# A change to a kernel

A Trainium2 kernel in Tile for eight cores. Each change is traced through the code before it is run; then its result is given, and at the end why.

## The inputs

From the reference program:

~~~python
D_MODEL = 1024
BATCH = 1
SEQ = 1024
DEPTH = 2
N_MIXERS = 2
N_LAYERS_A = (DEPTH + N_MIXERS - 1) // N_MIXERS
N_LAYERS_B = DEPTH // N_MIXERS
LRU_WIDTH = D_MODEL
LRU_HEADS = 4
LRU_HEAD_DIM = LRU_WIDTH // LRU_HEADS
CONV_WIDTH = 4
LRU_C = 8.0
MIN_RAD = 0.9
MAX_RAD = 0.999
POOL_WINDOWS = (2, 4, 8, 16)
POOL_GROUPS = len(POOL_WINDOWS)
POOL_GROUP_DIM = D_MODEL // POOL_GROUPS
D_FF = 4 * D_MODEL
N_MOD = 6
EPS = 1e-6
kernel_name = "hybrid_rglru_multiscale_pool_adaln"
_drawn_inputs = setup_float32
def setup_float32(seed: int = 0) -> dict:
    key = jax.random.key(0)
    ks = jax.random.split(key, 26)
    f32 = jnp.float32
    nrm = lambda k, shape, s: (jax.random.normal(k, shape, f32) * s)
    d, w, hd, na, nb = D_MODEL, LRU_WIDTH, LRU_HEAD_DIM, N_LAYERS_A, N_LAYERS_B
    rad = jnp.sqrt(jax.random.uniform(ks[15], (na, w), f32, MIN_RAD ** 2, MAX_RAD ** 2))
    return {
        "x": nrm(ks[0], (BATCH, SEQ, d), 1.0),
        "c": nrm(ks[1], (BATCH, d), 1.0),
        "w_mod": nrm(ks[2], (DEPTH, d, N_MOD * d), 0.5 * d ** -0.5),
        "b_mod": nrm(ks[3], (DEPTH, N_MOD * d), 0.02),
        "norm_mix_g": 1.0 + nrm(ks[4], (DEPTH, d), 0.05),
        "norm_ffn_g": 1.0 + nrm(ks[5], (DEPTH, d), 0.05),
        "lru_w_y": nrm(ks[6], (na, d, w), d ** -0.5),
        "lru_b_y": nrm(ks[7], (na, w), 0.02),
        "lru_w_in": nrm(ks[8], (na, d, w), d ** -0.5),
        "lru_b_in": nrm(ks[9], (na, w), 0.02),
        "lru_conv_w": nrm(ks[10], (na, CONV_WIDTH, w), CONV_WIDTH ** -0.5),
        "lru_conv_b": nrm(ks[11], (na, w), 0.02),
        "lru_w_a": nrm(ks[12], (na, LRU_HEADS, hd, hd), hd ** -0.5),
        "lru_b_a": nrm(ks[13], (na, LRU_HEADS, hd), 0.02),
        "lru_w_x": nrm(ks[14], (na, LRU_HEADS, hd, hd), hd ** -0.5),
        "lru_b_x": nrm(ks[16], (na, LRU_HEADS, hd), 0.02),
        "lru_lambda": jnp.log(rad) - jnp.log1p(-rad),
        "lru_w_out": nrm(ks[17], (na, w, d), w ** -0.5),
        "lru_b_out": nrm(ks[18], (na, d), 0.02),
        "pool_w": nrm(ks[19], (nb, POOL_GROUPS, POOL_GROUP_DIM, POOL_GROUP_DIM), POOL_GROUP_DIM ** -0.5),
        "pool_scale": 1.0 + nrm(ks[20], (nb, d), 0.1),
        "ffn_w1": nrm(ks[21], (DEPTH, d, D_FF), d ** -0.5),
        "ffn_w2": nrm(ks[22], (DEPTH, D_FF, d), D_FF ** -0.5),
        "final_norm_g": 1.0 + nrm(ks[23], (d,), 0.05),
    }
def setup_float32(seed=0):
    import zlib
    import numpy as np
    out = dict(_drawn_inputs(seed))
    spreads = {}
    factors = {'norm_mix_g': 3.223,
     'lru_b_y': 8.0,
     'lru_b_in': 5.359,
     'lru_conv_b': 5.288,
     'lru_b_a': 8.0,
     'lru_b_x': 8.0,
     'lru_b_out': 8.0,
     'norm_ffn_g': 3.31,
     'pool_scale': 3.232}
    for name, (base, spread) in spreads.items():
        noise = np.random.default_rng([zlib.crc32(name.encode()), seed]).standard_normal(out[name].shape)
        drawn = base * np.exp(spread * noise) if base else spread * noise
        out[name] = __import__('jax').numpy.asarray(drawn.astype(out[name].dtype))
    for name, factor in factors.items():
        out[name] = (out[name] * factor).astype(out[name].dtype)
    return out
def setup_inputs():
    return {k: jnp.asarray(v).astype(jnp.bfloat16) for k, v in setup_float32(0).items()}
~~~

## The kernel

This version passes the check below. Parts that the changes do not touch are left out, as marked.

~~~python
import numpy as np
import ml_dtypes
from concourse import mybir
import concourse.bass as bass
from concourse.libnrt import get_dma_mask_from_physical, logical_to_physical_core_id, PhysicalAddress
F32 = mybir.dt.float32
BF = mybir.dt.bfloat16
ALU = mybir.AluOpType
ACT = mybir.ActivationFunctionType
EPS = 1e-6
WINS = (2, 4, 8, 16)
def input_shard_spec():
    h = "hbm"
    return {
        "lru_w_y": (None, None, h), "lru_w_in": (None, None, h),
        "lru_b_y": (None, h), "lru_b_in": (None, h),
        "lru_conv_w": (None, None, h), "lru_conv_b": (None, h),
        "lru_w_a": (None, h, None, None), "lru_w_x": (None, h, None, None),
        "lru_b_a": (None, h, None), "lru_b_x": (None, h, None),
        "lru_lambda": (None, h), "lru_w_out": (None, h, None),
        "ffn_w1": (None, None, h), "ffn_w2": (None, h, None),
    }
# ... lines 23 to 48 left out
def kernel(tc, ins, outs):
    nc = tc.nc
    out = outs[0]
    POOL = mybir.EngineType.Pool
    EO = {POOL, mybir.EngineType.PE, mybir.EngineType.Activation, mybir.EngineType.DVE}
# ... lines 54 to 56 left out
    first_d = nc.inline_tensor(first_np, name="first_tab")
    pid = nc.sync.partition_id()
    gpid = nc.gpsimd.partition_id()
    from contextlib import ExitStack
    es = ExitStack()
    with es:
# ... lines 63 to 68 left out
        V, S, G, PE = nc.vector, nc.scalar, nc.gpsimd, nc.tensor
        def mm(name="mm"):
            return pp.tile([128, 512], F32, name=name, tag="mm")
        def sm(name="sm"):
            return ps.tile([128, 512], F32, name=name, tag="sm")
        def T(shape, dt, name, tag=None):
            return cp.tile(shape, dt, name=name, tag=tag or name)
        SYNC = mybir.DependencyInfo(mybir.DependencyClass.Sync, mybir.DependencyReason.DATA)
        issued = []
        def load(dst, src, depth=4):
            i = nc.sync.dma_start(out=dst, in_=src)
            if len(issued) >= depth:
                tc.add_manual_dep(i.ins, issued[-depth], SYNC, reason="load pacing")
            issued.append(i.ins.name)
        def load_split(dst, src, n):
            k = dst.shape[1] // n
            for i in range(n):
                load(dst[:, i * k:(i + 1) * k], src[:, i * k:(i + 1) * k])
        rows1 = T([8, 256], F32, "rows1")
        rows2 = T([32, 128], F32, "rows2")
        rows3 = T([48, 128], F32, "rows3")
        pfx = T([64, 128], F32, "pfx")
        qr_m = T([128, 8, 256], BF, "qr_m")
        idf = T([128, 128], F32, "idf")
        G.memset(idf[:], 0.0)
        G.affine_select(out=idf[:], in_=idf[:], compare_op=ALU.not_equal, fill=1.0, base=0,
                        pattern=[[-1, 128]], channel_multiplier=1)
# ... lines 96 to 99 left out
        def table(func):
            S.activation(dum[:], dum[:], func)
        lamr = T([4, 128], BF, "lamr")
        S.dma_start(out=lamr[:], in_=ins["lru_lambda"].rearrange("l (t p) -> (l t) p", p=128))
# ... lines 104 to 115 left out
        G.dma_start(out=xh[:], in_=ins["x"][0, bass.ds((gbase + 1020) % 1024, 4), :])
# ... lines 117 to 122 left out
        def rows_load(tile, srcs):
            a = 0
            for n, src in srcs:
                G.dma_start(out=tile[a:a + n, :], in_=src)
                a += n
# ... lines 128 to 132 left out
        wa, wx = wax[:, 0], wax[:, 1]
        load(wa, ins["lru_w_a"][0].rearrange("h (i p) j -> p (h i) j", p=128))
        load(wx, ins["lru_w_x"][0].rearrange("h (i p) j -> p (h i) j", p=128))
        load_split(wy, ins["lru_w_y"][0].rearrange("(k p) f -> p k f", p=128), 4)
        wmm = wp.tile([128, 8, 1280], BF, name="wmm", tag="wff")
        for i in range(4):
            load(wmm[:, 2 * i:2 * i + 2, 0:512], wmv[0, :, 2 * i:2 * i + 2, bass.ds(pid * 512 + 2048, 512)])
        bm2 = T([4, 128], BF, "bm2")
        bm3 = T([6, 128], BF, "bm3")
        nc.sync.dma_start(out=bm2[:], in_=ins["b_mod"][0, bass.ds(pid * 512 + 2048, 512)].rearrange("(q p) -> q p", p=128))
        nc.sync.dma_start(out=bm3[:], in_=ins["b_mod"][1, bass.ds(pid * 768, 768)].rearrange("(q p) -> q p", p=128))
        wout = T([128, 4, 1024], BF, "wout")
        load_split(wout, ins["lru_w_out"][0].rearrange("(k p) f -> p k f", p=128), 4)
        w1 = [None, None]
        w2 = [None, None]
        def load_w1(l):
            w1[l] = wp.tile([128, 8, 2048], BF, name=f"w1_{l}", tag="wff")
            v = ins["ffn_w1"][l].rearrange("(k p) f -> p k f", p=128)
            for hf in range(2):
                for i in range(8):
                    load(w1[l][:, i, hf * 1024:(hf + 1) * 1024], v[:, i, hf * 1024:(hf + 1) * 1024])
        def load_w2(l):
            w2[l] = wp.tile([128, 16, 1024], BF, name=f"w2_{l}", tag="wff")
            load_split(w2[l], ins["ffn_w2"][l].rearrange("(k p) f -> p k f", p=128), 16)
        load_w1(0)
        for i in range(8):
            load(wmm[:, i, 512:1280], wmv[1, :, i, bass.ds(pid * 768, 768)])
        load_w2(0)
        idb = T([128, 128], BF, "idb")
        V.tensor_copy(idb[:], idf[:])
        wps0 = [None]
        def warm(n):
            w_ = sm("warm")
            for i in range(n):
                PE.matmul(w_[:, 0:128], lhsT=ones[:], rhs=ones[:], start=True, stop=True)
        with tc.collective(replica_groups=[list(range(8))],
                           shared_outs=[rows1[:], rows2[:], rows3[:], pfx[:], qr_m[:]],
                           sems=6) as cc0:
            cc = cc0
            sems = list(cc.sems)
            rows_load(prmA, (
                (16, ins["norm_mix_g"].rearrange("l (t p) -> (l t) p", p=128)),
                (4, ins["lru_b_in"].rearrange("l (t p) -> (l t) p", p=128)),
                (16, ins["lru_conv_w"].rearrange("l k (t p) -> (l k t) p", p=128)),
                (4, ins["lru_conv_b"].rearrange("l (t p) -> (l t) p", p=128)),
            ))
            epst = T([128, 1], F32, "epst")
            V.memset(epst[:], EPS)
            table(ACT.Tanh)
            cth = T([8, 128], F32, "cth")
            S.activation(cth[:], crow[:], ACT.Tanh, scale=0.5)
            la = T([4, 128], F32, "la")
            cs = T([8, 128], F32, "cs")
            V.scalar_tensor_tensor(out=cs[:], in0=cth[:], scalar=1.0, in1=crow[:], op0=ALU.add, op1=ALU.mult)
            V.scalar_tensor_tensor(out=la[:], in0=lamr[:], scalar=-1.0, in1=lamr[:], op0=ALU.mult, op1=ALU.max)
            le = T([4, 128], F32, "le")
            S.activation(le[:], la[:], ACT.Exp, scale=-1.0)
            ll = T([4, 128], F32, "ll")
            S.activation(ll[:], le[:], ACT.Ln, bias=1.0)
# ... lines 192 to 212 left out
            inc = cc.remote_dma_broadcast_einops(rows1[:], mrow[:], remote_sem=sems[0], repeat="R p f -> S (R p) f")
            cc.wait_inc(sems[0], inc, acquire=[rows1[:]])
            rows_load(prmB, (
                (4, ins["lru_b_a"].rearrange("l h (t p) -> (l h t) p", p=128)),
# ... lines 217 to 239 left out
            for b in range(2):
                S.copy(xTb[:, 4 * b:4 * b + 4, :], rts[b][:].bitcast(BF).rearrange("p (a c) -> p a c", a=4))
            hts = [mm("ht") for _ in range(2)]
            htb = [h_[:].bitcast(BF).rearrange("p (a c) -> p a c", a=4) for h_ in hts]
            def ht_tr(i):
                for d in (0, 4, 1, 5, 2, 6, 3, 7):
                    PE.transpose(htb[d // 4][:, d % 4, i * 128:(i + 1) * 128], xn[i][:, d * 128:(d + 1) * 128], idb[:])
# ... lines 247 to 249 left out
            PA = T([128, 40], F32, "PA")
            V.tensor_copy(PA[:], ppa[:].bitcast(BF)[:, 0:40])
            ht_tr(1)
            htx = mm("htx")
            hxb = htx[:].bitcast(BF)[:, 0:32].rearrange("p (d c) -> p d c", c=4)
            for d in range(8):
                PE.transpose(hxb[:, d, :], xn[2][:, d * 128:(d + 1) * 128], idb[0:4, 0:4])
            V.reciprocal(lw[:], lw[:])
            V.tensor_tensor(ll[:], ll[:], lz[:], ALU.add)
            V.tensor_tensor(lw[:], lw[:], le[:], ALU.mult)
            V.tensor_tensor(ll[:], ll[:], lw[:], ALU.mult)
            dg = T([128, 16, 128], BF, "dg")
            def diag(q):
                V.tensor_scalar(dg[:, q, :], idb[:], PA[:, 20 + q:21 + q], None, ALU.mult)
            V.tensor_tensor(ll[:], lm[:], ll[:], ALU.subtract)
            mtp = sm("mtp")
            PE.transpose(mtp[:, 0:8], rows1[:, 0:128], idf[0:8, 0:8])
            PE.transpose(mtp[:, 8:16], rows1[:, 128:256], idf[0:8, 0:8])
            warm(14)
            mt1 = T([128, 16], F32, "mt1")
            V.tensor_copy(mt1[:].rearrange("p (r a) -> p r a", a=2), mtp[:, 0:16].rearrange("p (a r) -> p r a", a=2))
# ... lines 271 to 276 left out
            for d in range(4):
                V.tensor_scalar(hT[:, d, 4:260], htb[0][:, d, :], A0[:, d:d + 1], mt1[:, d:d + 1], ALU.mult, ALU.add)
                e = d + 4
                S.activation(hT[:, e, 4:260], htb[1][:, d, :], ACT.Identity, bias=mt1[:, e:e + 1], scale=A0[:, e:e + 1])
            for q in range(16):
                diag(q)
            xr = T([128, 4, 260], BF, "xr")
            for fp in range(2):
                xp = [mm("xin") for _ in range(2)]
                for ki, k in enumerate((0, 4, 1, 5, 2, 6, 3, 7)):
                    for a in range(2):
                        f = 2 * fp + a
                        PE.matmul(xp[a][:, 0:260], lhsT=win[:, k, f * 128:(f + 1) * 128], rhs=hT[:, k, :], start=ki == 0, stop=ki == 7)
                f = 2 * fp
                S.activation(xr[:, f, :], xp[0][:, 0:260], ACT.Identity, bias=PA[:, 16 + f:17 + f])
                V.tensor_scalar(xr[:, f + 1, :], xp[1][:, 0:260], PA[:, 17 + f:18 + f], None, ALU.add)
                G.tensor_scalar(xr[:, f:f + 2, 0:4], xr[:, f:f + 2, 0:4], cst[:, 24:25], None, ALU.mult)
            ygp = []
            def wy_mm(f):
                p_ = mm("yg")
                for k in range(8):
                    PE.matmul(p_[:, 0:256], lhsT=wy[:, k, f * 128:(f + 1) * 128], rhs=hT[:, k, 4:260], start=k == 0, stop=k == 7)
                ygp.append(p_)
            ppb = sm("ppb")
            PE.transpose(ppb[:].bitcast(BF)[:, 0:44], prmB[:], idb[0:44, 0:44])
            PB = T([128, 44], F32, "PB")
# ... lines 303 to 310 left out
            def conv(f):
                p_ = sm("cv")
                for k in range(4):
                    PE.matmul(p_[:, 0:256], lhsT=dg[:, k * 4 + f, :], rhs=xr[:, f, 1 + k:257 + k], start=k == 0, stop=k == 3)
                if f % 2:
                    V.tensor_scalar(xc[:, f, :], p_[:, 0:256], PA[:, 36 + f:37 + f], None, ALU.add)
                else:
                    S.activation(xc[:, f, :], p_[:, 0:256], ACT.Identity, bias=PA[:, 36 + f:37 + f])
# ... lines 319 to 325 left out
            def gate(f):
                hh, jt = f // 2, f % 2
                p_ = mm("gate")
                for g, w in enumerate((wa, wx)):
                    for it in range(2):
                        PE.matmul(p_[:, g * 256:g * 256 + 256], lhsT=w[:, 2 * hh + it, jt * 128:(jt + 1) * 128],
                                  rhs=xc[:, 2 * hh + it, :], start=it == 0, stop=it == 1)
                S.activation(thr[:, f, :], p_[:, 0:256], ACT.Tanh, bias=bah[:, f:f + 1], scale=0.5, accum_out=thsum[:, f:f + 1])
                S.activation(thi[:, f, :], p_[:, 256:512], ACT.Tanh, bias=bah[:, 4 + f:5 + f], scale=0.5)
                V.tensor_scalar(thr[:, f, :], thr[:, f, :], 1.0, k2[:, f:f + 1], ALU.add, ALU.mult)
                V.scalar_tensor_tensor(out=uu[:, f, :], in0=thi[:, f, :], scalar=1.0, in1=xc[:, f, :], op0=ALU.add, op1=ALU.mult)
            def head(hh):
                hs_ = slice(2 * hh, 2 * hh + 2)
                S.activation(tl[:, hs_, :], thr[:, hs_, :], ACT.Tanh, scale=-0.5)
                S.activation(av[:, hs_, :], thr[:, hs_, :], ACT.Exp)
            def head_u(hh):
                hs_ = slice(2 * hh, 2 * hh + 2)
                V.scalar_tensor_tensor(out=uu[:, hs_, :], in0=av[:, hs_, :], scalar=1.0, in1=uu[:, hs_, :], op0=ALU.add, op1=ALU.mult)
# ... lines 344 to 357 left out
            for f in range(1, 4):
                wy_mm(f)
            def mod_mm(q0, n):
                mp = sm("mp")
                for q in range(n):
                    for k in range(8):
                        PE.matmul(mp[:, q:q + 1], lhsT=wmm[:, k, (q0 + q) * 128:(q0 + q + 1) * 128], rhs=condT[:, k:k + 1], start=k == 0, stop=k == 7)
                return mp
            def mod_rows(q0, n, bias, rows, sem, mp):
                ms = T([128, n], F32, f"ms{q0}")
                V.tensor_copy(ms[:], mp[:, 0:n])
                mt = sm("mt")
                PE.transpose(mt[0:n, 0:128], ms[:], idf[:])
                mr = T([n, 128], F32, f"mr{q0}")
                V.tensor_tensor(mr[:], mt[0:n, 0:128], bias[:], ALU.add)
                inc = cc.remote_dma_broadcast_einops(rows[:], mr[:], remote_sem=sem, repeat="R q p -> S (R q) p")
                cc.wait_inc(sem, inc, acquire=[rows[:]])
            for hh in range(2):
                S.activation(tl[:, 2 * hh:2 * hh + 2, :], tl[:, 2 * hh:2 * hh + 2, :], ACT.Sqrt)
            mod_rows(0, 4, bm2, rows2, sems[2], mod_mm(0, 4))
            warm(46)
            head_u(1)
            G.tensor_tensor(uu[:, 1, :], uu[:, 1, :], tl[:, 1, :], ALU.mult)
# ... lines 381 to 390 left out
            inc = cc.remote_dma_broadcast_einops(pfx[:], prow[:], remote_sem=sems[1], repeat="R q p -> S (R q) p")
            cc.wait_inc(sems[1], inc, acquire=[pfx[:]])
            gl = T([128, 4, 256], BF, "gl", tag="gl")
            for f in range(4):
# ... lines 395 to 408 left out
            def ffn_mod(l, sc, sh):
                V.scalar_tensor_tensor(out=Af[l][:], in0=sc, scalar=1.0, in1=PB[:, 12 + 8 * l:20 + 8 * l], op0=ALU.add, op1=ALU.mult)
                V.tensor_copy(shb[l][:], sh)
# ... lines 412 to 423 left out
            def cb(a, b):
                return cst[:, a:b].unsqueeze(1).broadcast_to([128, 4, 8])
            V.tensor_tensor(Am[:], pbv[:, 0:4, :], cb(0, 8), ALU.mult)
            V.tensor_tensor(Am[:], Am[:], cb(8, 16), ALU.add)
# ... lines 428 to 432 left out
            def yvf(f):
                V.scalar_tensor_tensor(out=yv[:, f, :], in0=tl[:, f, :], scalar=0.5, in1=gl[:, f, :], op0=ALU.mult, op1=ALU.mult)
            for f in range(4):
                V.tensor_tensor_scan(tl[:, f, :], av[:, f, :], uu[:, f, :], hin[:, f, 7:8], ALU.mult, ALU.add)
                if f:
                    yvf(f - 1)
            yvf(3)
            def pair_send(dst, src, sem):
                for arm in tc.SwitchCoreId([POOL], n=128):
                    peer = int(arm) ^ 1
                    pa = PhysicalAddress.from_phys(peer)
                    cc.remote_dma(dst, src, remote_sem=sem, pid=pa.pnc, routing_id=pa.rid,
                                  dma_engine_mask=get_dma_mask_from_physical(int(arm), peer))
                cc.wait_inc(sem, 16, acquire=[dst])
            xA = T([128, 8, 258], BF, "xA", tag="thr")
            sqb = T([128, 8, 256], BF, "sqb", tag="thi")
            qm = T([128, 8, 256], BF, "qm", tag="hT")
            wps = [mm("wo") for _ in range(4)]
            for f in range(4):
                for d in range(8):
                    PE.matmul(wps[d // 2][:, (d % 2) * 256:(d % 2) * 256 + 256], lhsT=wout[:, f, d * 128:(d + 1) * 128],
                              rhs=yv[:, f, :], start=(f == 0 and d % 2 == 0), stop=f == 3, skip_group_check=True)
            x1 = T([128, 8, 256], F32, "x1")
            def own(d):
                src = wps[d // 2][:, (d % 2) * 256:(d % 2) * 256 + 256]
                V.scalar_tensor_tensor(out=x1[:, d, :], in0=src, scalar=gtm0[:, d:d + 1], in1=xTb[:, d, :], op0=ALU.mult, op1=ALU.add)
            for half in range(2):
                def qmd(d):
                    src = wps[d // 2][:, (d % 2) * 256:(d % 2) * 256 + 256]
                    S.activation(qm[:, d, :], src, ACT.Identity, scale=gtm0[:, d:d + 1], bias=gbo[:, d:d + 1])
                b = 4 * half
                qmd(b)
# ... lines 465 to 467 left out
                qmd(b + 2)
                qmd(b + 3)
                own(b)
                own(b + 1)
                sl = slice(4 * half, 4 * half + 4)
                pair_send(qr_m[:, sl, :], qm[:, sl, :], sems[3 + half])
            mod_rows(4, 6, bm3, rows3, sems[5], mod_mm(4, 6))
            warm(40)
            V.tensor_copy(xA[:, :, 256:257], shb[0][:].unsqueeze(2))
            def norm_x(d, l):
                S.activation(xA[:, d, 0:256], x1[:, d, :], ACT.Copy, scale=Af[l][:, d:d + 1])
            def norm_sq(d):
                if d < 5:
                    V.tensor_tensor(sqb[:, d, :], x1[:, d, :], x1[:, d, :], ALU.mult)
                else:
                    S.activation(sqb[:, d, :], x1[:, d, :], ACT.Square)
            us = T([128, 16, 256], BF, "us", tag="wout")
            cv = [T([128, 16], F32, f"cv{l}") for l in range(2)]
            def ffn_up(l, extra=None):
                s_ = rot.tile([128, 256], F32, name="s_", tag="s_", bufs=1)
                NG = 5
                grp = [mm("up") for _ in range(NG)]
                stp = sm("stp")
                def stat(k):
                    PE.matmul(stp[:, 0:256], lhsT=ones[:], rhs=sqb[:, k, :], start=k == 0, stop=k == 7)
                pend = []
                def second():
                    while pend:
                        f, t_ = pend.pop()
                        if f % 2:
                            S.activation(t_[:], t_[:], ACT.Relu)
                            S.activation(us[:, f, :], t_[:], ACT.Square)
                        else:
                            V.scalar_tensor_tensor(out=us[:, f, :], in0=t_[:], scalar=0.0, in1=t_[:], op0=ALU.max, op1=ALU.mult)
                def evac(f, p_):
                    S.copy(cv[l][:, f:f + 1], p_[:, 256:257])
                    t_ = rot.tile([128, 256], BF, name="t_", tag="t_", bufs=3)
                    V.scalar_tensor_tensor(out=t_[:], in0=s_[:], scalar=cv[l][:, f:f + 1], in1=p_[:, 0:256], op0=ALU.mult, op1=ALU.add)
                    second()
                    pend.append((f, t_))
                for k in range(8):
                    for f in range(NG):
                        PE.matmul(grp[f][:, 0:257], lhsT=w1[l][:, k, f * 128:(f + 1) * 128], rhs=xA[:, k, 0:257], start=k == 0, stop=k == 7)
                    if k >= 2:
                        stat(k - 2)
                stat(6)
                stat(7)
                mse = rot.tile([128, 256], F32, name="mse", tag="mse", bufs=1)
                V.tensor_scalar(mse[:], stp[:, 0:256], 1.0 / 1024, EPS, ALU.mult, ALU.add)
                S.activation(s_[:], mse[:], ACT.Sqrt)
                for f in range(NG):
                    evac(f, grp[f])
                for f in range(NG, 16):
                    p_ = mm("up2")
                    for k in range(8):
                        PE.matmul(p_[:, 0:257], lhsT=w1[l][:, k, f * 128:(f + 1) * 128], rhs=xA[:, k, 0:257], start=k == 0, stop=k == 7)
                    evac(f, p_)
                    if extra is not None:
                        extra(f)
                second()
                return mse
        gbc = T([128, 1024], BF, "gbc", tag="xh")
        bandG = T([128, 4, 256], BF, "bandG", tag="xn1")
        bandA = T([128, 4, 256], BF, "bandA", tag="xn2")
        bfx = T([128, 4, 32], BF, "bfx")
        wpl = T([128, 8, 256], BF, "wpl")
        load(gbc[:], ins["final_norm_g"][:].partition_broadcast(128))
        load(bandG[:], band_d[:, :, :])
        load(bfx[:], first_d[bass.ds(pid, 1), :, :, :].rearrange("r p g c -> (r p) g c"))
        load(wpl[:], ins["pool_w"][0].rearrange("g (i p) j -> p (g i) j", p=128))
        load_w1(1)
        with tc.collective(replica_groups=[list(range(8))], shared_outs=[qr_f[:], qr_l[:], zh[:], ev[:]], sems=18) as cc1:
            cc = cc1
            sf, sz, sl_, sg = list(cc.sems[0:5]), cc.sems[5], list(cc.sems[6:10]), list(cc.sems[10:18])
            for d in range(8):
                V.tensor_tensor(x1[:, d, :], x1[:, d, :], qr_m[:, d, :], ALU.add)
                norm_x(d, 0)
            for d in range(8):
                norm_sq(d)
            mt3 = T([128, 48], F32, "mt3")
            shm1, scm1, gtm1, shf1, scf1, gtf1 = (mt3[:, 8 * i:8 * i + 8] for i in range(6))
            A1 = T([128, 8], F32, "A1")
            gs1 = T([128, 8], F32, "gs1")
            wpA = wpl
            g_hi = T([48, 128], BF, "g_hi")
            g_lo = T([48, 128], BF, "g_lo")
            def layer1_mod(f):
                if f != 8:
                    return
                mp3 = sm("mp3")
                PE.transpose(mp3[:, 0:48], rows3[:], idf[0:48, 0:48])
                V.tensor_copy(mt3[:], mp3[:, 0:48])
                ffn_mod(1, scf1, shf1)
                V.tensor_copy(g_hi[:], rows3[:])
                V.tensor_tensor(g_lo[:], rows3[:], g_hi[:], ALU.subtract)
                V.scalar_tensor_tensor(out=A1[:], in0=scm1, scalar=1.0, in1=PA[:, 8:16], op0=ALU.add, op1=ALU.mult)
                V.tensor_tensor(gs1[:], gtm1, PB[:, 36:44], ALU.mult)
                for d in range(8):
                    S.activation(wpA[:, d, :], wpl[:, d, :], ACT.Copy, scale=A1[:, d:d + 1])
                S.copy(bandA[:], bandG[:])
                S.copy(bandA[:, :, 0:16], bfx[:, :, 0:16])
            mse = ffn_up(0, layer1_mod)
            load_w2(1)
            r2 = rot.tile([128, 256], F32, name="r2", tag="jk", bufs=1)
            V.reciprocal(r2[:], mse[:])
            qf = T([128, 8, 256], BF, "qf", tag="hT")
            xb2 = T([128, 8, 256], BF, "xb2", tag="dg")
            x2 = x1
            def arrive(ds):
                for d in ds:
                    V.tensor_tensor(xb2[:, d, :], x1[:, d, :], qr_f[:, d, :], ALU.add)
                    S.activation(sqb[:, d, :], xb2[:, d, :], ACT.Square)
            def arrive2(ds):
                for d in ds:
                    V.tensor_tensor(x2[:, d, :], x1[:, d, :], qr_f[:, d, :], ALU.add)
            pieces = ((0, 1), (2, 3), (4, 5), (6,), (7,))
            for i, ds in enumerate(pieces):
                p_ = mm("dn")
                for a, d in enumerate(ds):
                    for f in range(16):
                        PE.matmul(p_[:, a * 256:a * 256 + 256], lhsT=w2[0][:, f, d * 128:(d + 1) * 128],
                                  rhs=us[:, f, :], start=f == 0, stop=f == 15)
                sl = slice(ds[0], ds[-1] + 1)
                for a, d in enumerate(ds):
                    V.scalar_tensor_tensor(out=qf[:, d, :], in0=p_[:, a * 256:a * 256 + 256], scalar=gtf0[:, d:d + 1], in1=r2[:], op0=ALU.mult, op1=ALU.mult)
                pair_send(qr_f[:, sl, :], qf[:, sl, :], sf[i])
                for d in ds:
                    (V if i > 2 else G).tensor_tensor(x1[:, d, :], x1[:, d, :], qf[:, d, :], ALU.add)
                if i:
                    arrive(pieces[i - 1])
                    if i < 4:
                        arrive2(pieces[i - 1])
            sst = sm("sst")
            gps = []
            zps = [[mm("z") for _ in range(2)] for _ in range(2)]
            def zmm(g):
                for tt in range(2):
                    for i in range(2):
                        PE.matmul(zps[tt][g // 2][:, (g % 2) * 256:(g % 2) * 256 + 256], lhsT=xb2[:, 2 * g + i, tt * 128:(tt + 1) * 128],
                                  rhs=wpA[:, 2 * g + i, :], start=i == 0, stop=i == 1)
            for g in range(3):
                zmm(g)
            def sstm(ds):
                for d in ds:
                    for tt in range(2):
                        PE.matmul(sst[:, tt:tt + 1], lhsT=sqb[:, d, tt * 128:(tt + 1) * 128], rhs=ones[:, 0:1],
                                  start=d == 0 and tt == 0, stop=d == 7, skip_group_check=True)
            sstm(range(7))
            warm(30)
            arrive((7,))
            zmm(3)
            sstm((7,))
            gtb = T([128, 1024], F32, "gtb", tag="tl")
            for half in range(2):
                gp = mm("gp")
                for t in range(4):
                    R = 40 + 4 * half + t
                    for i, part in enumerate((g_hi, g_lo)):
                        PE.matmul(gp[:, t * 128:(t + 1) * 128], lhsT=idb[0:48, R:R + 1].broadcast_to([48, 128]), rhs=part[:], start=i == 0, stop=i == 1)
                gps.append(gp)
            rst = T([128, 2], F32, "rst")
            V.tensor_scalar(rst[:], sst[:, 0:2], 1.0 / 1024, EPS, ALU.mult, ALU.add)
            S.activation(rst[:], rst[:], ACT.Sqrt)
            V.reciprocal(rst[:], rst[:])
            zs = [T([128, 1024], BF, f"zs{tt}", tag=("xr", "xc")[tt]) for tt in range(2)]
            for tt in (1, 0):
                S.activation(zs[tt][:, 0:512], zps[tt][0][:], ACT.Copy, scale=rst[:, tt:tt + 1])
                V.tensor_scalar(zs[tt][:, 512:1024], zps[tt][1][:], rst[:, tt:tt + 1], None, ALU.mult)
            for half in range(2):
                S.copy(gtb[:, half * 512:(half + 1) * 512], gps[half][:])
            arrive2((6, 7))
            for arm in tc.SwitchCoreId([POOL], n=128):
                r = arm.logical % 8
                tgt = logical_to_physical_core_id(arm.logical - r + (r + 2) % 8, arm.node_id_4)
                pa = PhysicalAddress.from_phys(tgt)
                cc.remote_dma(zh[:], zs[1][112:128, :], remote_sem=sz, pid=pa.pnc, routing_id=pa.rid,
                              dma_engine_mask=get_dma_mask_from_physical(int(arm), tgt))
                src = logical_to_physical_core_id(arm.logical - r + (r + 6) % 8, arm.node_id_4)
                cc.wait_inc(sz, bin(get_dma_mask_from_physical(src, int(arm))).count("1"), acquire=[zh[:]])
            x3 = x1
            pos = []
            for jp in range(4):
                p_ = mm("po")
                pos.append(p_)
                for a in range(2):
                    jt = 2 * jp + a
                    o = a * 256
                    js = slice(jt * 128, (jt + 1) * 128)
                    PE.matmul(p_[:, o:o + 256], lhsT=zs[0][:, js], rhs=bandA[:, jp, :], start=a == 0, stop=True, skip_group_check=True)
                    PE.matmul(p_[:, o + 128:o + 256], lhsT=zs[1][:, js], rhs=bandG[:, jp, 0:128], start=False, stop=True, skip_group_check=True)
            V.tensor_copy(xA[:, :, 256:257], shb[1][:].unsqueeze(2))
            for jp in range(4):
                p_ = pos[jp]
                for a in range(2):
                    jt = 2 * jp + a
                    o = a * 256
                    js = slice(jt * 128, (jt + 1) * 128)
                    PE.matmul(p_[:, o:o + 16], lhsT=zh[:, js], rhs=bfx[0:16, jp, 16:32], start=False, stop=True, skip_group_check=True)
                for a in range(2):
                    d = 2 * jp + a
                    V.scalar_tensor_tensor(out=x3[:, d, :], in0=p_[:, a * 256:a * 256 + 256], scalar=gs1[:, d:d + 1], in1=x2[:, d, :], op0=ALU.mult, op1=ALU.add)
                    norm_x(d, 1)
            for d in range(8):
                norm_sq(d)
# ... lines 672 to 674 left out
            def token_major(f):
                if f == 5:
# ... lines 677 to 680 left out
                    V.tensor_scalar(rt1[:], st[:, 0:2], 1.0 / 1024, EPS, ALU.mult, ALU.add)
                    V.reciprocal(rt1[:], rt1[:])
                    for d in range(8):
                        S.activation(x3b[:, d, :], x3[:, d, :], ACT.Copy)
                if f in (9, 10):
                    tt = f - 9
                    tp = sm("tp")
                    tpb = tp[:].bitcast(BF)
                    for d in range(8):
                        PE.transpose(tpb[:, d * 128:(d + 1) * 128], x3b[:, d, tt * 128:(tt + 1) * 128], idb[:])
                    S.copy(xtm[:, tt, :], tpb[:])
            ffn_up(1, token_major)
            q1 = T([128, 2, 1024], BF, "q1", tag="hT")
            x4 = [T([128, 1024], F32, "x4a", tag="xTb"), T([128, 1024], F32, "x4b", tag="dg")]
            fo = T([128, 2, 1024], BF, "fo", tag="xtt")
            fs = T([128, 2, 4], F32, "fs")
            fr = T([128, 2], F32, "fr")
            ov = out[0].rearrange("(r p) d -> p r d", p=128)
            for tt in range(2):
                V.memset(fs[:, tt, :], 0.0)
                for half in range(2):
                    hsl = slice(half * 512, (half + 1) * 512)
                    p_ = mm("dn1")
                    for f in range(16):
                        PE.matmul(p_[:], lhsT=us[:, f, tt * 128:(tt + 1) * 128], rhs=w2[1][:, f, hsl], start=f == 0, stop=f == 15)
                    V.scalar_tensor_tensor(out=q1[:, tt, hsl], in0=p_[:], scalar=rt1[:, tt:tt + 1], in1=gtb[:, hsl], op0=ALU.mult, op1=ALU.mult)
                    sem = sl_[2 * tt + half]
                    for arm in tc.SwitchCoreId([POOL], n=128):
                        peer = int(arm) ^ 1
                        pa = PhysicalAddress.from_phys(peer)
                        pr = slice(64, 128) if arm.logical % 2 == 0 else slice(0, 64)
                        cc.remote_dma(qr_l[pr, tt, hsl], q1[pr, tt, hsl], remote_sem=sem, pid=pa.pnc, routing_id=pa.rid,
                                      dma_engine_mask=get_dma_mask_from_physical(int(arm), peer))
                    cc.wait_inc(sem, 16, acquire=[qr_l[:, tt, hsl]])
                    V.tensor_tensor(x4[tt][:, hsl], xtm[:, tt, hsl], q1[:, tt, hsl], ALU.add)
                    for e in range(2):
                        esl = slice(half * 512 + e * 256, half * 512 + e * 256 + 256)
                        V.tensor_tensor(x4[tt][:, esl], x4[tt][:, esl], qr_l[:, tt, esl], ALU.add)
                        jk = T([128, 256], BF, "jkk", tag="cs")
                        S.activation(jk[:], x4[tt][:, esl], ACT.Square, accum_out=fs[:, tt, 2 * half + e:2 * half + e + 1])
                    if half == 0:
                        G.tensor_tensor(x4[tt][:, hsl], x4[tt][:, hsl], gbc[:, hsl], ALU.mult)
                V.reduce_sum(fr[:, tt:tt + 1], fs[:, tt, :], axis=mybir.AxisListType.X)
                S.activation(fr[:, tt:tt + 1], fr[:, tt:tt + 1], ACT.Sqrt, scale=1.0 / 1024, bias=epst[:])
                V.reciprocal(fr[:, tt:tt + 1], fr[:, tt:tt + 1])
                S.activation(fo[:, tt, 0:512], x4[tt][:, 0:512], ACT.Copy, scale=fr[:, tt:tt + 1])
                V.scalar_tensor_tensor(out=fo[:, tt, 512:1024], in0=x4[tt][:, 512:1024], scalar=fr[:, tt:tt + 1], in1=gbc[:, 512:1024], op0=ALU.mult, op1=ALU.mult)
                for arm in tc.SwitchCoreId([POOL], n=128):
                    r = arm.logical % 8
                    phys = [logical_to_physical_core_id(arm.logical - r + q, arm.node_id_4) for q in range(8)]
                    pa = PhysicalAddress.from_phys(phys[0])
                    j, h = r // 2, r % 2
                    pr = slice(64 * h, 64 * h + 64)
                    if r:
                        cc.remote_dma(ev[pr, 2 * j + tt, :], fo[pr, tt, :], remote_sem=sg[4 * tt + j], pid=pa.pnc, routing_id=pa.rid,
                                      dma_engine_mask=get_dma_mask_from_physical(int(arm), phys[0]))
                    else:
                        for q in range(4):
                            n = sum(bin(get_dma_mask_from_physical(phys[2 * q + e], int(arm))).count("1") for e in range(2) if 2 * q + e)
                            cc.wait_inc(sg[4 * tt + q], n, acquire=[ev[:, 2 * q + tt, :]])
                nc.sync.dma_start(out=ov[0:64, tt, :], in_=fo[0:64, tt, :])
                nc.sync.dma_start(out=ov[64:128, tt, :], in_=ev[64:128, tt, :])
# ... lines 743 to 745 left out
~~~

## The check

Each version is built for the chip and then run in the instruction-level simulator with its race detector on. The run must end, and the outputs must be finite and agree with the reference within bounds. A version can fail by a data race, a semaphore race, a deadlock, NaN or inf, wrong values, a read of memory that it has not written, or a refusal by the build. The simulator fills memory that was never written with NaN and refuses most reads of bytes that still belong to an earlier tile. Tile gives a tile its slot at its first write; tiles of one tag take their slots in the order in which the code first writes them, while other ready work may be reordered; a deadlock over slots is found when the kernel is built.

## Change 1, to the kernel above

~~~diff
--- before.py
+++ after.py
@@ -75,11 +75,13 @@
             return cp.tile(shape, dt, name=name, tag=tag or name)
         SYNC = mybir.DependencyInfo(mybir.DependencyClass.Sync, mybir.DependencyReason.DATA)
         issued = []
-        def load(dst, src, depth=4):
+        pace = [4]
+        def load(dst, src):
             i = nc.sync.dma_start(out=dst, in_=src)
-            if len(issued) >= depth:
-                tc.add_manual_dep(i.ins, issued[-depth], SYNC, reason="load pacing")
+            if len(issued) >= pace[0]:
+                tc.add_manual_dep(i.ins, issued[-pace[0]], SYNC, reason="load pacing")
             issued.append(i.ins.name)
+            return i
         def load_split(dst, src, n):
             k = dst.shape[1] // n
             for i in range(n):
@@ -150,10 +152,13 @@
             v = ins["ffn_w1"][l].rearrange("(k p) f -> p k f", p=128)
             for hf in range(2):
                 for i in range(8):
+                    if l == 1 and hf == 0 and i == 1:
+                        pace[0] = 4
                     load(w1[l][:, i, hf * 1024:(hf + 1) * 1024], v[:, i, hf * 1024:(hf + 1) * 1024])
         def load_w2(l):
             w2[l] = wp.tile([128, 16, 1024], BF, name=f"w2_{l}", tag="wff")
             load_split(w2[l], ins["ffn_w2"][l].rearrange("(k p) f -> p k f", p=128), 16)
+        pace[0] = 3
         load_w1(0)
         for i in range(8):
             load(wmm[:, i, 512:1280], wmv[1, :, i, bass.ds(pid * 768, 768)])
@@ -166,8 +171,8 @@
             for i in range(n):
                 PE.matmul(w_[:, 0:128], lhsT=ones[:], rhs=ones[:], start=True, stop=True)
         with tc.collective(replica_groups=[list(range(8))],
-                           shared_outs=[rows1[:], rows2[:], rows3[:], pfx[:], qr_m[:]],
-                           sems=6) as cc0:
+                           shared_outs=[rows1[:], rows2[:], pfx[:], qr_m[:]],
+                           sems=5) as cc0:
             cc = cc0
             sems = list(cc.sems)
             rows_load(prmA, (
@@ -254,14 +259,9 @@
             hxb = htx[:].bitcast(BF)[:, 0:32].rearrange("p (d c) -> p d c", c=4)
             for d in range(8):
                 PE.transpose(hxb[:, d, :], xn[2][:, d * 128:(d + 1) * 128], idb[0:4, 0:4])
-            V.reciprocal(lw[:], lw[:])
-            V.tensor_tensor(ll[:], ll[:], lz[:], ALU.add)
-            V.tensor_tensor(lw[:], lw[:], le[:], ALU.mult)
-            V.tensor_tensor(ll[:], ll[:], lw[:], ALU.mult)
             dg = T([128, 16, 128], BF, "dg")
             def diag(q):
                 V.tensor_scalar(dg[:, q, :], idb[:], PA[:, 20 + q:21 + q], None, ALU.mult)
-            V.tensor_tensor(ll[:], lm[:], ll[:], ALU.subtract)
             mtp = sm("mtp")
             PE.transpose(mtp[:, 0:8], rows1[:, 0:128], idf[0:8, 0:8])
             PE.transpose(mtp[:, 8:16], rows1[:, 128:256], idf[0:8, 0:8])
@@ -280,6 +280,11 @@
                 S.activation(hT[:, e, 4:260], htb[1][:, d, :], ACT.Identity, bias=mt1[:, e:e + 1], scale=A0[:, e:e + 1])
             for q in range(16):
                 diag(q)
+            V.reciprocal(lw[:], lw[:])
+            V.tensor_tensor(ll[:], ll[:], lz[:], ALU.add)
+            V.tensor_tensor(lw[:], lw[:], le[:], ALU.mult)
+            V.tensor_tensor(ll[:], ll[:], lw[:], ALU.mult)
+            V.tensor_tensor(ll[:], lm[:], ll[:], ALU.subtract)
             xr = T([128, 4, 260], BF, "xr")
             for fp in range(2):
                 xp = [mm("xin") for _ in range(2)]
@@ -364,8 +369,11 @@
                         PE.matmul(mp[:, q:q + 1], lhsT=wmm[:, k, (q0 + q) * 128:(q0 + q + 1) * 128], rhs=condT[:, k:k + 1], start=k == 0, stop=k == 7)
                 return mp
             def mod_rows(q0, n, bias, rows, sem, mp):
-                ms = T([128, n], F32, f"ms{q0}")
-                V.tensor_copy(ms[:], mp[:, 0:n])
+                if q0 == 0:
+                    ms = T([128, n], F32, f"ms{q0}")
+                    V.tensor_copy(ms[:], mp[:, 0:n])
+                else:
+                    ms = mp
                 mt = sm("mt")
                 PE.transpose(mt[0:n, 0:128], ms[:], idf[:])
                 mr = T([n, 128], F32, f"mr{q0}")
@@ -437,12 +445,24 @@
                 if f:
                     yvf(f - 1)
             yvf(3)
+            def sibling(arm, dst, src, sem):
+                peer = int(arm) ^ 1
+                pa = PhysicalAddress.from_phys(peer)
+                mask = get_dma_mask_from_physical(int(arm), peer)
+                parts = [(dst, src, mask)]
+                if int(arm) == 127:
+                    low = mask & -mask
+                    while bin(low).count("1") < 8:
+                        low |= (mask & ~low) & -(mask & ~low)
+                    h_ = dst.shape[-1] // 2
+                    ix = (slice(None),) * (len(dst.shape) - 1)
+                    parts = [(dst[ix + (slice(0, h_),)], src[ix + (slice(0, h_),)], low),
+                             (dst[ix + (slice(h_, 2 * h_),)], src[ix + (slice(h_, 2 * h_),)], mask & ~low)]
+                for d_, s_, m_ in parts:
+                    cc.remote_dma(d_, s_, remote_sem=sem, pid=pa.pnc, routing_id=pa.rid, dma_engine_mask=m_)
             def pair_send(dst, src, sem):
                 for arm in tc.SwitchCoreId([POOL], n=128):
-                    peer = int(arm) ^ 1
-                    pa = PhysicalAddress.from_phys(peer)
-                    cc.remote_dma(dst, src, remote_sem=sem, pid=pa.pnc, routing_id=pa.rid,
-                                  dma_engine_mask=get_dma_mask_from_physical(int(arm), peer))
+                    sibling(arm, dst, src, sem)
                 cc.wait_inc(sem, 16, acquire=[dst])
             xA = T([128, 8, 258], BF, "xA", tag="thr")
             sqb = T([128, 8, 256], BF, "sqb", tag="thi")
@@ -471,8 +491,10 @@
                 own(b + 1)
                 sl = slice(4 * half, 4 * half + 4)
                 pair_send(qr_m[:, sl, :], qm[:, sl, :], sems[3 + half])
-            mod_rows(4, 6, bm3, rows3, sems[5], mod_mm(4, 6))
-            warm(40)
+            mp1p = mod_mm(4, 6)
+            mp1 = T([128, 6], F32, "mp1")
+            S.copy(mp1[:], mp1p[:, 0:6])
+            warm(30)
             V.tensor_copy(xA[:, :, 256:257], shb[0][:].unsqueeze(2))
             def norm_x(d, l):
                 S.activation(xA[:, d, 0:256], x1[:, d, :], ACT.Copy, scale=Af[l][:, d:d + 1])
@@ -535,13 +557,15 @@
         load(bandG[:], band_d[:, :, :])
         load(bfx[:], first_d[bass.ds(pid, 1), :, :, :].rearrange("r p g c -> (r p) g c"))
         load(wpl[:], ins["pool_w"][0].rearrange("g (i p) j -> p (g i) j", p=128))
-        load_w1(1)
-        with tc.collective(replica_groups=[list(range(8))], shared_outs=[qr_f[:], qr_l[:], zh[:], ev[:]], sems=18) as cc1:
+        with tc.collective(replica_groups=[list(range(8))], shared_outs=[rows3[:], qr_f[:], qr_l[:], zh[:], ev[:]], sems=19) as cc1:
             cc = cc1
             sf, sz, sl_, sg = list(cc.sems[0:5]), cc.sems[5], list(cc.sems[6:10]), list(cc.sems[10:18])
             for d in range(8):
-                V.tensor_tensor(x1[:, d, :], x1[:, d, :], qr_m[:, d, :], ALU.add)
+                last = V.tensor_tensor(x1[:, d, :], x1[:, d, :], qr_m[:, d, :], ALU.add)
                 norm_x(d, 0)
+            issued.append(last.ins.name)
+            pace[0] = 1
+            load_w1(1)
             for d in range(8):
                 norm_sq(d)
             mt3 = T([128, 48], F32, "mt3")
@@ -552,7 +576,9 @@
             g_hi = T([48, 128], BF, "g_hi")
             g_lo = T([48, 128], BF, "g_lo")
             def layer1_mod(f):
-                if f != 8:
+                if f == 6:
+                    mod_rows(4, 6, bm3, rows3, cc.sems[18], mp1)
+                if f != 13:
                     return
                 mp3 = sm("mp3")
                 PE.transpose(mp3[:, 0:48], rows3[:], idf[0:48, 0:48])
@@ -562,10 +588,8 @@
                 V.tensor_tensor(g_lo[:], rows3[:], g_hi[:], ALU.subtract)
                 V.scalar_tensor_tensor(out=A1[:], in0=scm1, scalar=1.0, in1=PA[:, 8:16], op0=ALU.add, op1=ALU.mult)
                 V.tensor_tensor(gs1[:], gtm1, PB[:, 36:44], ALU.mult)
-                for d in range(8):
-                    S.activation(wpA[:, d, :], wpl[:, d, :], ACT.Copy, scale=A1[:, d:d + 1])
-                S.copy(bandA[:], bandG[:])
-                S.copy(bandA[:, :, 0:16], bfx[:, :, 0:16])
+                G.tensor_copy(bandA[:], bandG[:])
+                G.tensor_copy(bandA[:, :, 0:16], bfx[:, :, 0:16])
             mse = ffn_up(0, layer1_mod)
             load_w2(1)
             r2 = rot.tile([128, 256], F32, name="r2", tag="jk", bufs=1)
@@ -593,6 +617,9 @@
                 pair_send(qr_f[:, sl, :], qf[:, sl, :], sf[i])
                 for d in ds:
                     (V if i > 2 else G).tensor_tensor(x1[:, d, :], x1[:, d, :], qf[:, d, :], ALU.add)
+                if i < 2:
+                    for d in range(4 * i, 4 * i + 4):
+                        S.activation(wpA[:, d, :], wpl[:, d, :], ACT.Copy, scale=A1[:, d:d + 1])
                 if i:
                     arrive(pieces[i - 1])
                     if i < 4:
@@ -613,7 +640,7 @@
                         PE.matmul(sst[:, tt:tt + 1], lhsT=sqb[:, d, tt * 128:(tt + 1) * 128], rhs=ones[:, 0:1],
                                   start=d == 0 and tt == 0, stop=d == 7, skip_group_check=True)
             sstm(range(7))
-            warm(30)
+            warm(6)
             arrive((7,))
             zmm(3)
             sstm((7,))
@@ -646,9 +673,17 @@
                 cc.wait_inc(sz, bin(get_dma_mask_from_physical(src, int(arm))).count("1"), acquire=[zh[:]])
             x3 = x1
             pos = []
+            def halo(jp):
+                for a in range(2):
+                    jt = 2 * jp + a
+                    o = a * 256
+                    js = slice(jt * 128, (jt + 1) * 128)
+                    PE.matmul(pos[jp][:, o:o + 16], lhsT=zh[:, js], rhs=bfx[0:16, jp, 16:32], start=False, stop=True, skip_group_check=True)
             for jp in range(4):
                 p_ = mm("po")
                 pos.append(p_)
+                if jp > 1:
+                    halo(jp - 2)
                 for a in range(2):
                     jt = 2 * jp + a
                     o = a * 256
@@ -658,11 +693,10 @@
             V.tensor_copy(xA[:, :, 256:257], shb[1][:].unsqueeze(2))
             for jp in range(4):
                 p_ = pos[jp]
-                for a in range(2):
-                    jt = 2 * jp + a
-                    o = a * 256
-                    js = slice(jt * 128, (jt + 1) * 128)
-                    PE.matmul(p_[:, o:o + 16], lhsT=zh[:, js], rhs=bfx[0:16, jp, 16:32], start=False, stop=True, skip_group_check=True)
+                if jp == 0:
+                    halo(2)
+                    halo(3)
+                    warm(24)
                 for a in range(2):
                     d = 2 * jp + a
                     V.scalar_tensor_tensor(out=x3[:, d, :], in0=p_[:, a * 256:a * 256 + 256], scalar=gs1[:, d:d + 1], in1=x2[:, d, :], op0=ALU.mult, op1=ALU.add)
@@ -706,11 +740,8 @@
                     V.scalar_tensor_tensor(out=q1[:, tt, hsl], in0=p_[:], scalar=rt1[:, tt:tt + 1], in1=gtb[:, hsl], op0=ALU.mult, op1=ALU.mult)
                     sem = sl_[2 * tt + half]
                     for arm in tc.SwitchCoreId([POOL], n=128):
-                        peer = int(arm) ^ 1
-                        pa = PhysicalAddress.from_phys(peer)
                         pr = slice(64, 128) if arm.logical % 2 == 0 else slice(0, 64)
-                        cc.remote_dma(qr_l[pr, tt, hsl], q1[pr, tt, hsl], remote_sem=sem, pid=pa.pnc, routing_id=pa.rid,
-                                      dma_engine_mask=get_dma_mask_from_physical(int(arm), peer))
+                        sibling(arm, qr_l[pr, tt, hsl], q1[pr, tt, hsl], sem)
                     cc.wait_inc(sem, 16, acquire=[qr_l[:, tt, hsl]])
                     V.tensor_tensor(x4[tt][:, hsl], xtm[:, tt, hsl], q1[:, tt, hsl], ALU.add)
                     for e in range(2):
@@ -719,7 +750,7 @@
                         jk = T([128, 256], BF, "jkk", tag="cs")
                         S.activation(jk[:], x4[tt][:, esl], ACT.Square, accum_out=fs[:, tt, 2 * half + e:2 * half + e + 1])
                     if half == 0:
-                        G.tensor_tensor(x4[tt][:, hsl], x4[tt][:, hsl], gbc[:, hsl], ALU.mult)
+                        V.tensor_tensor(x4[tt][:, hsl], x4[tt][:, hsl], gbc[:, hsl], ALU.mult)
                 V.reduce_sum(fr[:, tt:tt + 1], fs[:, tt, :], axis=mybir.AxisListType.X)
                 S.activation(fr[:, tt:tt + 1], fr[:, tt:tt + 1], ACT.Sqrt, scale=1.0 / 1024, bias=epst[:])
                 V.reciprocal(fr[:, tt:tt + 1], fr[:, tt:tt + 1])
~~~

### Trace

1. Hunks, in diff order.
 - `load` paces by `pace[0]` instead of `depth=4` and returns `i`.
 - `load_w1` sets `pace[0] = 4` at `l == 1 and hf == 0 and i == 1`; `pace[0] = 3` before `load_w1(0)`.
 - `cc0` loses `rows3` and one semaphore (6 to 5).
 - The five-op Vector chain on `lw`/`ll` [4,128] moves below the `diag` loop.
 - `mod_rows` uses `mp` directly when `q0 != 0`.
 - `sibling` replaces the remote DMA in `pair_send`; physical core 127 sends two halves.
 - `mod_mm(4, 6)` is evacuated to `mp1`; `warm(40)` becomes `warm(30)`.
 - `load_w1(1)` (tag `wff`) moves into `cc1`; `cc1` gains `rows3` and semaphore 18.
 - `layer1_mod`: rows sent at f = 6, the rest at f = 13; `bandA` copies go to GpSimd.
 - `wpA` scaling moves into the down loop, i = 0 and 1; `warm(30)` becomes `warm(6)`.
 - `halo` takes the `zh` matmuls out of the last loop; `warm(24)` is added.
 - The `qr_l` sends use `sibling`; the `x4 * gbc` product moves to Vector.

2. Pacing. With `pace[0] = 3` each load waits on `issued[-3]`; the earlier loads already number more than three, so the index exists. Before `load_w1(1)` the list ends `bfx, wpl, last`. Trip i = 0 has pace 1 and waits on `last`. Trip i = 1 resets to 4; the list ends `bfx, wpl, last, w0`, so it waits on `bfx`. Trip i = 2 waits on `wpl`, i = 3 on `last`, i = 4 on `w0`. The tail of the list is always an instruction traced earlier.

 Could `last` depend on a load behind it? `last` is `V.tensor_tensor(x1..., qr_m...)`, which needs `own`, the peer's `qm` and the Pool wait on `sems[4]`. None reads `w1[1]`. The edges point backward only, so no cycle arises.

3. Slots of `wff`. First writes run `wmm`, `w1_0`, `w2_0`, `w1_1`, `w2_1`, unchanged. The number of slots is in omitted lines, but the order is the same. The last reader of `wmm` is `mod_mm(4, 6)`, still traced before `load_w1(1)`. `mod_rows` at f = 6 reads `mp1`, not `wmm`, so the `wmm` slot is not held into `ffn_up`. `w1[1]` is first read in `ffn_up(1)`. Closed by `mp1p = mod_mm(4, 6)` standing in its old place.

4. Semaphores of `cc0`. Printed uses: `sems[0]`, `sems[1]`, `sems[2]`, and `sems[3 + half]` = 3 and 4. Five suffice; the only printed use of `sems[5]` is deleted. In `cc1`: `sf` 0-4, `sz` 5, `sl_` 6-9, `sg` 10-17, and `cc.sems[18]`: 19 in all.

 Which `cc` does `mod_rows` use at f = 6? It closes over the name `cc`, and `cc = cc1` runs before `ffn_up(0, layer1_mod)`. That collective declares `rows3[:]`, so destination and semaphore belong to the same one. The wait is by the returned `inc`, once.

5. `rows3` contents. Writers are the eight broadcasts at f = 6; the readers `PE.transpose(mp3..., rows3[:])` and `g_hi`/`g_lo` come at f = 13, after `cc.wait_inc(sem, inc, acquire=[rows[:]])`. `extra(f)` runs for f = 5 to 15, so both 6 and 13 occur. Nothing local touches `rows3` before, so an early remote arrival overwrites no live data.

 Can Pool deadlock? Each core's broadcast needs `mp1`, `bm3` and one PE transpose, and it precedes its own wait. No core needs another's wait on `rows3` to finish before sending. No cycle.

6. `mp1` path. `S.copy(mp1[:], mp1p[:, 0:6])` reads PSUM on ScalarE, which is allowed, and writes an SBUF fp32 tile [128,6]. All six columns are written by `mod_mm` (q 0 to 5, `wmm` columns 512 to 1279). Later `start=True` matmuls clear bits, not data, as the PSUM page of the Trainium skill states, so finished columns survive. `PE.transpose(mt[0:6, 0:128], mp1[:], idf[:])` then has an SBUF operand, as PE requires. `mp1` replaces `ms4` of the same shape; space does not grow.

7. The moved `lw`/`ll` chain. Inside the printed lines nothing between old and new place reads `ll`, `lw`, `lz` or `lm`. The omitted lines 271 to 276 lie in that gap, and `k2` is computed in unprinted code; a reader of `ll` there would take the old value. Printed lines show none, and the order of the five ops themselves is kept (`reciprocal`, add, multiply, multiply, subtract).

8. `sibling`. For arms other than 127 `parts` has one entry, identical to the old call. For 127: `low` starts with the lowest bit and gains one bit per trip until it has 8. With the mask of 16 implied by `wait_inc(sem, 16)`, the rest has 8. Would the receiver still see 16? The `zh` and `sg` waits count mask bits, so 8 + 8 = 16, and only both halves together reach the count. Halves are `[0:h_)` and `[h_:2*h_)` of an even last dimension (256 or 512), so all bytes are sent once. `int(arm)` and the mask are Python integers, as `bin(...)` on the same function shows.

9. `layer1_mod` at f = 13. `A1`, `gs1`, `ffn_mod(1, ...)` follow `mt3`. First use of `A1` is now the down loop: i = 0 scales d 0-3, i = 1 scales d 4-7. `zmm` comes after that loop and reads all eight of `wpA`; each slice is scaled once, in place. `Af[1]` and `shb[1]` are first read after the base matmuls of the pool step.

 `bandA` on GpSimd: both operands are SBUF bf16, so no PSUM is touched. The second copy overwrites columns 0:16 on the same partitions, hence the same Q7 cores, and Tile orders the overlap anyway. PE reads `bandA` only in the `pos` loop.

10. PSUM in the pool step. At jp = 2 `halo(0)` runs, at jp = 3 `halo(1)`, then `halo(2)` and `halo(3)` at jp = 0 of the second loop. Each pos bank: `start=True` at a = 0 clears the bank's bits, the a = 1 matmul of `zs[0]` overwrites clear columns, and `halo` adds with `start=False` on columns o:o+16 that are already set. Is any halo before its base matmul? `halo(0)` runs after trip 0 finished, `halo(1)` after trip 1. `pos.append(p_)` precedes it, so the index exists. Matmuls complete in program order on TensorE, so each add follows its base, and the start of another bank does not clear these bits.

 Does PE waiting on `zh` block anything that `zh` needs? The peers' `zs` come from `zmm`, `sstm` and the ScalarE/VectorE copies, all earlier on PE. No cycle. The four `zps` and two `gps` are drained by instructions independent of `halo`.

 `warm(24)` takes an `sm` tile after `sst` was read into `rst`; it writes only its own bank.

11. Last hunk. `V.tensor_tensor(x4 * gbc)` has both SBUF inputs from partition 0, so the quadrant hazard does not apply. It follows the `jk` reads of the same `x4` half in trace order; Tile tracks that overlap. The later `fo` reads see the product as before.

12. Weighing. No printed line gives a certain fault. The riskiest new access is `rows3` under `cc1`, written remotely at f = 6 and read at f = 13; it is closed by `cc.wait_inc(sem, inc, acquire=[rows[:]])` with `cc` rebound to `cc1`. The residual risk is a reader of `ll` in lines 271 to 276, and the builder's handling of the manual edge to a Vector instruction. The forecast is that the version passes.

Verdict before the run: it passes the check (chance of passing: 83 in 100).

### Result

The version was refused by the build.

~~~text
AssertionError: expected contiguous dims after the partition dim: ap=[[2048, 128], [256, 4], [1, 128]]
~~~

## Trying a fix

The message rejects an access pattern of 128 partitions, step 2048, then 4 rows of 128 elements, step 256. `qm` and `qr_m` are [128, 8, 256], so a partition step is 8 * 256 = 2048; `sl` takes 4 rows. In the first `pair_send`, the arm 127 in `sibling` halves the last dimension, `h_ = 256 // 2 = 128`. Each row then ends 128 elements before the next begins, so the dims after the partition are no longer one run. The halving lines in `sibling` set it off. The three two-row pieces of `qf` would meet the same refusal. A repair that keeps the two sends can halve the bytes while keeping each partition's run whole. Halving dimension 0 does so for all callers, also for one-row pieces and the 64-partition `q1` sends; halving dimension 1 would not serve one-row pieces.

~~~diff
--- before.py
+++ after.py
@@ -455,8 +455,8 @@
                     while bin(low).count("1") < 8:
                         low |= (mask & ~low) & -(mask & ~low)
-                    h_ = dst.shape[-1] // 2
+                    h_ = dst.shape[0] // 2
                     ix = (slice(None),) * (len(dst.shape) - 1)
-                    parts = [(dst[ix + (slice(0, h_),)], src[ix + (slice(0, h_),)], low),
-                             (dst[ix + (slice(h_, 2 * h_),)], src[ix + (slice(h_, 2 * h_),)], mask & ~low)]
+                    parts = [(dst[(slice(0, h_),) + ix], src[(slice(0, h_),) + ix], low),
+                             (dst[(slice(h_, 2 * h_),) + ix], src[(slice(h_, 2 * h_),) + ix], mask & ~low)]
                 for d_, s_, m_ in parts:
                     cc.remote_dma(d_, s_, remote_sem=sem, pid=pa.pnc, routing_id=pa.rid, dma_engine_mask=m_)
~~~

Each half keeps the free dims of the unsplit send, which the passing kernel already used. The halves cover 64 + 64 or 32 + 32 partitions once each, with 8 engines apiece, so partitions per engine stay at 8 or 4 and the count stays 16. The build stopped at an early send, so the pacing edge to `last`, `rows3` under `cc1` and the `halo` order are still untested. That leaves a moderate risk; a pass is likely. Chance of passing: 79 in 100.

The patched version passed the check.

The run confirms that halving dimension 0 gives operands that the build accepts, and that the whole version passes; it was not run on a chip. The patch cures the fault and adds no order. It gives up no part of the change: core 127 still sends two halves under two masks of eight. In the printed code only `sibling` halves an operand, so no second place needs mending. The figure of 8 or 4 partitions per engine assumes an even spread, which the run does not show.

## Why change 1 failed

The rule that decides the case comes from the message: a `remote_dma` operand must be contiguous after the partition dim. Before the change these lines were protected because `pair_send` passed whole blocks. Blocks of 256 at step 256 join into one run in each partition, and the unchanged arms still send them so. The 2-D `qr_l` halves would have stayed contiguous under either cut.

On a chip. The build refuses this version, so no program exists and nothing reaches a chip.

The trace in hindsight. Step 8 went wrong. It closed on "Halves are `[0:h_)` and `[h_:2*h_)` of an even last dimension (256 or 512), so all bytes are sent once". It counted bytes and semaphore increments and took any slice for a legal `remote_dma` operand; the access pattern was never written out. The existing sends of `zh[:]`, `ev[pr, 2 * j + tt, :]` and `qr_l[pr, tt, hsl]` are all one run per partition, a sign that the new form was different in kind.

Steps 2 and 5 treat `cc.wait_inc` as a Pool wait. By default it executes nothing; later accesses to the acquired buffers wait, so the add into `x1` waits itself and `cc.wait_inc` itself does not hold Pool. Their conclusions of no cycle stand.

The doubts about `ll` and the manual edge in step 12 were not borne out: the patched version leaves both as the change made them, and it passed.

To carry over. When a change splits a `remote_dma` operand, write out the access pattern of each part after the partition dim: cutting the last dim of a multi-block slice leaves gaps that this builder refuses, while cutting the partition dim keeps each partition's run whole.
